# A change to a kernel

A Trainium2 kernel in Tile for eight cores. Each change is traced through the code before it is run; then its result is given, and at the end why.

## The inputs

From the reference program:

~~~python
D_MODEL = 1024
BATCH = 1
SEQ = 2048
DEPTH = 1
D_INNER = 2 * D_MODEL
GLA_WIDTH = D_INNER // 2
MLSTM_WIDTH = D_INNER - GLA_WIDTH
GLA_HEADS = 4
GLA_KEY_WIDTH = GLA_WIDTH // 2
GLA_DK = GLA_KEY_WIDTH // GLA_HEADS
GLA_DV = GLA_WIDTH // GLA_HEADS
GLA_GATE_RANK = 16
GLA_GATE_TAU = 16.0
MLSTM_HEADS = 4
MLSTM_DH = MLSTM_WIDTH // MLSTM_HEADS
QKV_BLOCK = 4
QKV_NBLOCKS = MLSTM_WIDTH // QKV_BLOCK
CONV_WIDTH = 4
CHUNK = 64
EPS = 1e-6
SPLIT_SIZES = (GLA_KEY_WIDTH, GLA_KEY_WIDTH, GLA_WIDTH, GLA_WIDTH, GLA_GATE_RANK, MLSTM_WIDTH, MLSTM_WIDTH)
PROJ_WIDTH = sum(SPLIT_SIZES)
kernel_name = "hymba_style_gla_mlstm_hybrid"
_first_inputs = setup_float32
_narrow_inputs = setup_float32
~~~

## The kernel

This version passes the check below. Parts that the changes do not touch are left out, as marked.

~~~python
import contextlib
import numpy as np
import concourse.bass as bass
import concourse.tile as tile
from concourse import mybir
from concourse.libnrt import (
    PhysicalAddress,
    get_dma_mask_from_physical,
    logical_to_physical_core_id,
)
BF = mybir.dt.bfloat16
F32 = mybir.dt.float32
I32 = mybir.dt.int32
ACT = mybir.ActivationFunctionType
OP = mybir.AluOpType
POOL = mybir.EngineType.Pool
GROUPS = [list(range(8))]
T = 1024
NT = 8
EPS = 1e-6
def input_shard_spec():
    return {}
def _const_tables():
    j = np.arange(128)[:, None]
    i = np.arange(128)[None, :]
    ident = (j == i).astype(np.float32)
    tri = (j <= i).astype(np.float32)
    pbias = np.where(j <= i, 0.0, 1e30).astype(np.float32)
    blk = (j // 4 == i // 4).astype(np.float32)
    ones = np.ones((128, 128), np.float32)
    cmask = np.full((128, 16), -1e30, np.float32)
    for m in range(16):
        cmask[m, :m] = 0.0
    cmask[16:, :] = 0.0
    sel7 = np.zeros((128, 128), np.float32)
    sel7[7, :] = 1.0
    common = np.concatenate([ident, tri, pbias, blk, ones, cmask, sel7], axis=1)
    half = np.zeros((2, 128, 9), np.float32)
    for f in range(2):
        half[f, :, 0] = f
        for c in range(8):
            half[f, f * 8 + c, 1 + c] = 1.0
    return common, half.reshape(256, 9)
def kernel(tc: tile.TileContext, ins: dict, outs: list) -> None:
    nc = tc.nc
    x, w_in, w_out = ins["x"][0], ins["w_in"], ins["w_out"]
    out = outs[0][0]
    common_np, half_np = _const_tables()
    common_d = nc.inline_tensor(common_np, name="ctab")
    half_d = nc.inline_tensor(half_np, name="htab")
    pid = nc.partition_id()
    h = pid // 2
    hf = pid % 2
    v, s, g, pe, sy = nc.vector, nc.scalar, nc.gpsimd, nc.tensor, nc.sync
    st = contextlib.ExitStack()
    with st:
        P = st.enter_context(tc.sbuf_pool(name="persist", bufs=1))
        W = st.enter_context(tc.sbuf_pool(name="work", bufs=2))
        J = st.enter_context(tc.sbuf_pool(name="junkp", bufs=2))
        F4 = st.enter_context(tc.sbuf_pool(name="f4", bufs=4))
        T2 = st.enter_context(tc.sbuf_pool(name="t2", bufs=6))
        W4 = st.enter_context(tc.sbuf_pool(name="w4", bufs=5))
        PA = st.enter_context(tc.psum_pool(name="pa", bufs=4))
        PB = st.enter_context(tc.psum_pool(name="pb", bufs=2))
        def bank(dt=F32):
            return PA.tile([128, 512 if dt == F32 else 1024], dt, tag="bank", name="bank")
        def two():
            return PB.tile([128, 2, 512], F32, tag="two", name="two")
        grecv = P.tile([128, 8, 16], F32, name="grecv")
        recvS = P.tile([128, 770], BF, name="recvS")
        orecv = [P.tile([128, 2, 8, 64], BF, name=f"orecv{r}") for r in range(4)]
        xall = P.tile([128, 8, 1024], BF, name="xall")
        uT = P.tile([128, 8, T], BF, name="uT")
        yrecv = [xall, uT]
        cc = st.enter_context(
            tc.collective(
                replica_groups=GROUPS,
                shared_outs=[grecv[:], recvS[:]] + [o[:] for o in orecv] + [xall[:], uT[:]],
                sems=8,
            )
        )
        xv = x[bass.ds(hf * 1024, 1024), :].rearrange("(t p) d -> p t d", p=128)
        sy.dma_start(out=xall[:, 0:1, :], in_=xv[:, 0:1, :])
        sy.dma_start(out=xall[:, 1:2, :], in_=xv[:, 1:2, :])
        sy.dma_start(out=xall[:, 2:4, :], in_=xv[:, 2:4, :])
        ident = P.tile([128, 128], F32, name="ident")
        s.dma_start(out=ident[:], in_=common_d[:, 0:128])
        vecb = P.tile([128, 25], BF, name="vecb")
        s.dma_start(out=vecb[:, 0:8], in_=ins["norm_g"][:].rearrange("(t p) -> p t", p=128))
        halo = J.tile([3, 1024], BF, tag="junk", name="halo")
        s.dma_start(out=halo[:], in_=x[bass.ds(hf * 1021, 3), :])
        htab = P.tile([128, 9], F32, name="htab_s")
        s.dma_start(out=htab[:], in_=half_d[bass.ds(hf * 128, 128), :])
        def wload(name, off, n):
            wt = (W4.tile([128, 8, n], BF, tag="w4", name=name) if n == 256
                  else T2.tile([128, 8, n], BF, tag="t2", name=name))
            sy.dma_start(out=wt[:], in_=w_in[:, bass.ds(off, n)].rearrange("(k p) n -> p k n", p=128))
            return wt
        wxm = wload("wxm", 3088 + h * 256, 256)
        sy.dma_start(out=xall[:, 4:6, :], in_=xv[:, 4:6, :])
        sy.dma_start(out=xall[:, 6:8, :], in_=xv[:, 6:8, :])
        for t in range(2):
            g.dma_start(out=vecb[:, 8 + t * 4 : 12 + t * 4],
                        in_=ins["conv_w"][:, bass.ds(h * 256 + t * 128, 128)].rearrange("k p -> p k"))
        for off, n, src in [
            (16, 2, ins["conv_b"][bass.ds(h * 256, 256)].rearrange("(t p) -> p t", p=128)),
            (18, 2, ins["mlstm_skip"][bass.ds(h * 256, 256)].rearrange("(t p) -> p t", p=128)),
            (20, 2, ins["mlstm_norm_g"][bass.ds(h, 1), :].rearrange("a (t p) -> p (a t)", p=128)),
            (22, 2, ins["gla_norm_g"][bass.ds(h, 1), :].rearrange("a (t p) -> p (a t)", p=128)),
            (24, 1, ins["b_gla_gate"][bass.ds(h * 128, 128)].rearrange("(t p) -> p t", p=128)),
        ]:
            g.dma_start(out=vecb[:, off : off + n], in_=src)
        bd4 = P.tile([128, 6, 4], BF, name="bd4")
        for q, nm in enumerate(("w_q_m", "w_k_m", "w_v_m")):
            g.dma_start(
                out=bd4[:, q * 2 : q * 2 + 2, :],
                in_=ins[nm][bass.ds(h * 64, 64), :, :]
                .rearrange("n d e -> (n d) e")
                .rearrange("(t p) e -> p t e", p=128),
            )
        ctab = P.tile([128, common_np.shape[1] - 128], F32, name="ctab_s")
        s.dma_start(out=ctab[:], in_=common_d[:, 128:])
        wg4 = P.tile([128, 2, 3, 2, 4], BF, name="wg4")
        for gi, nm in enumerate(("w_igate", "w_fgate")):
            for q in range(3):
                g.dma_start(
                    out=wg4[:, gi, q, :, :],
                    in_=ins[nm][bass.ds(q * 1024 + h * 256, 256), :].rearrange("(t p) e -> p t e", p=128),
                )
        bg = P.tile([128, 2], BF, name="bg")
        for gi, nm in enumerate(("b_igate", "b_fgate")):
            g.dma_start(out=bg[:, gi : gi + 1], in_=ins[nm][bass.ds(h, 1)].partition_broadcast(128))
        wup = P.tile([16, 128], BF, name="wup")
        g.dma_start(out=wup[:], in_=ins["w_gla_gate_up"][:, bass.ds(h * 128, 128)])
        wvr = W4.tile([128, 8, 272], BF, tag="w4", name="wvr")
        sy.dma_start(out=wvr[:, :, 256:272], in_=w_in[:, 3072:3088].rearrange("(k p) n -> p k n", p=128))
        sy.dma_start(out=wvr[:, :, 0:256],
                     in_=w_in[:, bass.ds(1024 + h * 256, 256)].rearrange("(k p) n -> p k n", p=128))
        wk = wload("wk", 512 + h * 128, 128)
        wzg = wload("wzg", 2048 + h * 256, 256)
        wzm = wload("wzm", 4112 + h * 256, 256)
        wq = wload("wq", h * 128, 128)
        wouts = P.tile([128, 16, 1024], BF, name="wouts")
        fg = P.tile([128, 1024], BF, name="fg")
        sy.dma_start(out=fg[:], in_=ins["final_norm_g"][:].partition_broadcast(128))
        for q in range(4):
            sy.dma_start(out=wouts[:, q * 4 : q * 4 + 4, :],
                         in_=w_out[q * 512 : (q + 1) * 512, :].rearrange("(k p) n -> p k n", p=128))
        trif = ctab[:, 0:128]
        pbias = ctab[:, 128:256]
        blkf = ctab[:, 256:384]
        onesf = ctab[:, 384:512]
        cmask = ctab[0:16, 512:528]
        sel7 = ctab[0:16, 528:656]
        idf = ident[:]
        flag = htab[:, 0:1]
        idb = P.tile([128, 128], BF, name="idb")
        v.tensor_copy(out=idb[:], in_=idf)
        trii = trif.bitcast(I32)
        epsb = P.tile([128, 1], F32, name="epsb")
        v.memset(epsb[:], EPS)
        oneb = P.tile([128, 1], F32, name="oneb")
        v.memset(oneb[:], 1.0)
        vec = P.tile([128, 25], F32, name="vec")
        v.tensor_copy(out=vec[:, 0:8], in_=vecb[:, 0:8])
        g.tensor_copy(out=vec[:, 8:25], in_=vecb[:, 8:25])
        ssq = P.tile([128, 9], F32, name="ssq")
        rstd = P.tile([128, 9], F32, name="rstd")
        hT = P.tile([128, 8, 3], BF, name="hT")
        def rms_stats(dst, src, n, t):
            junk = J.tile([128, 1024], BF, tag="junk", name="junk")
            if t % 2 == 0:
                s.activation(junk[0:n, :], src, ACT.Square, accum_out=dst)
            else:
                v.scalar_tensor_tensor(out=junk[0:n, :], in0=src, scalar=1.0, in1=src,
                                       op0=OP.mult, op1=OP.mult, accum_out=dst)
        def rstd_of(dst, src, inv_n, n=128):
            i = s.activation(dst, src, ACT.Sqrt, bias=epsb[0:n, :], scale=inv_n)
            v.reciprocal(out=dst, in_=dst)
            return i
        def transposes(t0):
            for t in (t0, t0 + 1):
                rms_stats(ssq[:, t : t + 1], xall[:, t, :], 128, t)
            last = rstd_of(rstd[:, t0 : t0 + 2], ssq[:, t0 : t0 + 2], 1.0 / 1024)
            for t in (t0, t0 + 1):
                eng = v if t % 2 == 0 else g
                eng.tensor_scalar(out=xall[:, t, :], in0=xall[:, t, :], scalar1=rstd[:, t : t + 1],
                                  scalar2=None, op0=OP.mult)
            for kk in range(2):
                bk = bank(BF)
                for k2 in range(4):
                    for t in range(2):
                        pe.transpose(bk[:, k2 * 256 + t * 128 : k2 * 256 + (t + 1) * 128],
                                     xall[:, t0 + t, (kk * 4 + k2) * 128 : (kk * 4 + k2 + 1) * 128], idb[:])
                for k2 in range(4):
                    k = kk * 4 + k2
                    dst = uT[:, k, t0 * 128 : t0 * 128 + 256]
                    src = bk[:, k2 * 256 : (k2 + 1) * 256]
                    if k2 % 2 == 0:
                        s.activation(dst, src, ACT.Copy, scale=vec[:, k : k + 1])
                    else:
                        v.tensor_scalar(out=dst, in0=src, scalar1=vec[:, k : k + 1], scalar2=None, op0=OP.mult)
            return last
        xmT = P.tile([128, 2, 3 + T], BF, name="xmT")
        cT = P.tile([128, 2, T], BF, name="cT")
        def xm_stage(n):
            for t in range(2):
                bk = bank()
                for k in range(8):
                    pe.matmul(bk[:], wxm[:, k, t * 128 : (t + 1) * 128], uT[:, k, n * 512 : (n + 1) * 512],
                              start=(k == 0), stop=(k == 7))
                v.tensor_copy(out=xmT[:, t, 3 + n * 512 : 3 + (n + 1) * 512], in_=bk[:])
        transposes(0)
        transposes(2)
        hn = J.tile([3, 1024], BF, tag="junk", name="hn")
        rms_stats(ssq[0:3, 8:9], halo[:], 3, 0)
        rstd_of(rstd[0:3, 8:9], ssq[0:3, 8:9], 1.0 / 1024, 3)
        v.tensor_scalar(out=hn[:], in0=halo[:], scalar1=rstd[0:3, 8:9], scalar2=flag[0:3, :],
                        op0=OP.mult, op1=OP.mult)
        hb = bank(BF)
        for k in range(8):
            pe.transpose(hb[:, k * 4 : k * 4 + 3], hn[:, k * 128 : (k + 1) * 128], idb[0:3, 0:3])
        v.tensor_tensor(out=hT[:], in0=hb[:, 0:32].rearrange("p (k c) -> p k c", c=4)[:, :, 0:3],
                        in1=vec[:, 0:8].unsqueeze(2).to_broadcast([128, 8, 3]), op=OP.mult)
        xm_stage(0)
        hps = bank()
        for t in range(2):
            for k in range(8):
                pe.matmul(hps[:, t * 4 : t * 4 + 3], wxm[:, k, t * 128 : (t + 1) * 128], hT[:, k, :],
                          start=(k == 0), stop=(k == 7))
        v.tensor_copy(out=xmT[:, :, 0:3], in_=hps[:, 0:8].rearrange("p (t c) -> p t c", c=4)[:, :, 0:3])
# ... lines 232 to 234 left out
        dg = P.tile([128, 2, 4, 128], BF, name="dg")
        for t in range(2):
            for k in range(4):
                g.tensor_scalar(out=dg[:, t, k, :], in0=idb[:], scalar1=vec[:, 8 + t * 4 + k : 9 + t * 4 + k],
                                scalar2=None, op0=OP.mult)
        bd = P.tile([128, 6, 128], BF, name="bd")
        for q in range(6):
            g.tensor_tensor(
                out=bd[:, q, :].rearrange("p (n e) -> p n e", e=4),
                in0=blkf.rearrange("p (n e) -> p n e", e=4),
                in1=bd4[:, q, :].unsqueeze(1).to_broadcast([128, 32, 4]), op=OP.mult)
        bdt_ps = bank(BF)
        for q in range(6):
            pe.transpose(bdt_ps[:, q * 128 : (q + 1) * 128], bd[:, q, :], idb[:])
        bdt = J.tile([128, 1024], BF, tag="junk", name="bdt")
        v.tensor_copy(out=bdt[:, 0:768], in_=bdt_ps[:, 0:768])
        def bdq(q):
            return bdt[:, q * 128 : (q + 1) * 128]
        wg_ps = bank()
        for t in range(2):
            pe.matmul(wg_ps[:, t * 8 : t * 8 + 8], bdq(t), wg4[:, :, 0, t, :], start=True, stop=False)
            pe.matmul(wg_ps[:, t * 8 : t * 8 + 8], bdq(2 + t), wg4[:, :, 1, t, :], start=False, stop=True)
            pe.matmul(wg_ps[:, 16 + t * 8 : 24 + t * 8], bdq(4 + t), wg4[:, :, 2, t, :], start=True, stop=True)
        for t in range(2):
            pe.matmul(wg_ps[:, 128 + t * 128 : 256 + t * 128], bdq(2 + t), bdq(t), start=True, stop=True)
        wgc = P.tile([128, 32], BF, name="wgc")
        v.tensor_copy(out=wgc[:], in_=wg_ps[:, 0:32])
        kq = P.tile([128, 2, 128], BF, name="kq")
        v.tensor_scalar(out=kq[:].rearrange("p t c -> p (t c)"), in0=wg_ps[:, 128:384], scalar1=1.0 / 16,
                        scalar2=None, op0=OP.mult)
        with tc.issue_after(last_sqrt.ins):
            for n in range(2):
                for t in range(2):
                    bk = bank()
                    for k in range(4):
                        pe.matmul(bk[:], dg[:, t, k, :], xmT[:, t, n * 512 + k : n * 512 + k + 512],
                                  start=(k == 0), stop=(k == 3))
                    s.activation(cT[:, t, n * 512 : (n + 1) * 512], bk[:], ACT.Silu, bias=vec[:, 16 + t : 17 + t])
        gps = bank()
        for c in range(NT):
            gsl = gps[:, c * 8 : c * 8 + 8]
            for t in range(2):
                pe.matmul(gsl, cT[:, t, c * 128 : (c + 1) * 128], wgc[:, t * 8 : t * 8 + 8], start=(t == 0), stop=False)
            for t in range(2):
                pe.matmul(gsl, xmT[:, t, 3 + c * 128 : 3 + (c + 1) * 128], wgc[:, 16 + t * 8 : 24 + t * 8],
                          start=False, stop=(t == 1))
        gpart = P.tile([128, 4, 2, 8, 2], F32, name="gpart")
        for a in range(2):
            v.tensor_copy(out=gpart[:, :, a, :, :],
                          in_=gps[:, 0:64].rearrange("p (c q e) -> p e c q", c=8, q=2))
        inc = cc.remote_dma_broadcast_einops(
            grecv[:], gpart[:].rearrange("p e a c q -> p (e a c q)"), remote_sem=cc.sems[0],
            rearrange="R p (S q) -> S p R q", sizes={"q": 16})
        cc.wait_inc(cc.sems[0], inc, acquire=[grecv[:]])
        vg = P.tile([128, NT, 256], BF, name="vg")
        rtok = P.tile([128, NT, 16], BF, name="rtok")
        for t in range(NT):
            bk = bank()
            for k in range(8):
                pe.matmul(bk[:, 0:272], uT[:, k, t * 128 : (t + 1) * 128], wvr[:, k, :],
                          start=(k == 0), stop=(k == 7))
            v.tensor_copy(out=rtok[:, t, :], in_=bk[:, 256:272])
# ... lines 297 to 300 left out
        rT = T2.tile([16, T], BF, tag="t2", name="rT")
        v.tensor_copy(out=rT[:], in_=rps[0:16, :])
        gsum = P.tile([128, 2, 8, 2], F32, name="gsum")
# ... lines 304 to 306 left out
        ia = P.tile([128, 16], F32, name="ia")
        zf = P.tile([128, 16], F32, name="zf")
# ... lines 309 to 311 left out
        nab = F4.tile([128, T + 16], F32, tag="f4", name="nab")
        zmn = F4.tile([128, T], F32, tag="f4", name="zmn")
        Sp = F4.tile([128, T], F32, tag="f4", name="Sp")
# ... lines 315 to 323 left out
        lf = P.tile([128, 16], F32, name="lf")
# ... lines 325 to 330 left out
        rf = P.tile([128, 9], F32, name="rf")
        v.tensor_copy(out=rf[:, 0:8], in_=Sp3[:, :, 63])
        v.tensor_copy(out=rf[:, 8:9], in_=Sp[:, T - 1 : T])
        df = F4.tile([128, T], F32, tag="f4", name="df")
        v.tensor_tensor(out=df[:].rearrange("p (c t) -> p c t", t=128), in0=Sp3,
                        in1=rf[:, 0:8].unsqueeze(2).to_broadcast([128, 8, 128]), op=OP.subtract)
        ke = T2.tile([128, T], BF, tag="t2", name="ke")
        s.activation(ke[:], df[:], ACT.Exp, scale=1.0 / 16)
        eg2 = P.tile([128, 16], F32, name="eg2")
# ... lines 340 to 344 left out
        qe = T2.tile([128, T], BF, tag="t2", name="qe")
        def proj(wt, col, dstfn):
            tw = two()
            for n in range(2):
                for k in range(8):
                    pe.matmul(tw[:, n, :], wt[:, k, col : col + 128], uT[:, k, n * 512 : (n + 1) * 512],
                              start=(k == 0), stop=(k == 7))
            dstfn(tw[:].rearrange("p n t -> p (n t)"))
        kg = P.tile([128, T], BF, name="kg")
        proj(wk, 0, lambda ps: v.tensor_tensor(out=kg[:], in0=ps, in1=ke[:], op=OP.mult))
        ktk = T2.tile([128, T], BF, tag="t2", name="ktk")
# ... lines 356 to 359 left out
        Q = P.tile([128, 2, 256], F32, name="Q")
        Rb = P.tile([128, 8, 256], BF, name="Rb")
        sendS = P.tile([128, 770], BF, name="sendS")
# ... lines 363 to 372 left out
        tot = P.tile([128, 16], F32, name="tot")
        v.tensor_copy(out=tot[:], in_=bps[:, 16:32])
        inc_ = P.tile([128, 16], F32, name="inc_")
        zero16 = P.tile([128, 16], F32, name="zero16")
        v.memset(zero16[:], 0.0)
        v.tensor_tensor_scan(out=inc_[:], data0=tot[:], data1=zero16[:], initial=0.0, op0=OP.add, op1=OP.add)
        Bt = P.tile([128, 16], F32, name="Bt")
        v.tensor_tensor(out=inc_[:], in0=inc_[:], in1=tot[:], op=OP.subtract)
        v.tensor_tensor(out=Bt[:], in0=bps[:, 0:16], in1=inc_[:], op=OP.add)
        gt = P.tile([128, 16], F32, name="gt")
# ... lines 383 to 385 left out
        cm = P.tile([16, 128], F32, name="cm")
        gT = P.tile([16, 128], F32, name="gT")
        v.tensor_copy(out=gT[:], in_=gtp[0:16, 0:128])
        v.tensor_tensor_scan(out=cm[:], data0=gT[:], data1=gT[:], initial=-1e30, op0=OP.max, op1=OP.max)
        dgm = P.tile([16, 16], F32, name="dgm")
# ... lines 391 to 393 left out
        off = P.tile([16, 16], F32, name="off")
        v.tensor_tensor(out=off[:], in0=cps[0:16, 0:16], in1=cmask, op=OP.add)
        om = P.tile([16, 1], F32, name="om")
        v.tensor_reduce(out=om[:], in_=off[:], axis=mybir.AxisListType.X, op=OP.max)
        Mx = P.tile([16, 128], F32, name="Mx")
# ... lines 399 to 402 left out
        mt = P.tile([128, 16], F32, name="mt")
        v.tensor_tensor(out=mt[:], in0=Bt[:], in1=mtp[:, 0:16], op=OP.add)
        Mp = P.tile([128, 9], F32, name="Mp")
# ... lines 406 to 412 left out
        def own(name, src):
            d = P.tile([128, 8], F32, name=name + "d")
            o = P.tile([128, 8], F32, name=name)
            v.tensor_tensor(out=d[:], in0=src[:, 8:16], in1=src[:, 0:8], op=OP.subtract)
            v.scalar_tensor_tensor(out=o[:], in0=d[:], scalar=flag, in1=src[:, 0:8], op0=OP.mult, op1=OP.add)
            return o
        gow = own("gow", gt)
        mow = own("mow", mt)
        mex = P.tile([128, 4, 8], F32, name="mex")
# ... lines 422 to 431 left out
        vm = P.tile([128, NT, 257], BF, name="vm")
        g.memset(vm[:, :, 256:257], 1.0)
        for t2 in range(4):
# ... lines 435 to 441 left out
        C = P.tile([128, 2, 2, 257], F32, name="C")
        Cb = P.tile([128, 8, 2, 257], BF, name="Cb")
        for c in range(8):
            bk = bank()
            for d in range(2):
                pe.matmul(bk[:, d * 128 : (d + 1) * 128], cT[:, d, c * 128 : (c + 1) * 128], kq[:, d, :],
                          start=True, stop=True)
            km = W.tile([128, 256], BF, tag="km", name="km")
            s.activation(km[:], bk[:, 0:256], ACT.Copy, scale=wkx[:, c : c + 1])
            for d in range(2):
                bk = bank()
                pe.matmul(bk[:, 0:257], km[:, d * 128 : (d + 1) * 128], vm[:, c, :], start=True, stop=True)
                nx = (c + 1) % 2
                if c == 0:
                    s.copy(C[:, nx, d, :], bk[:, 0:257])
                else:
                    dst = C[:, nx, d, :] if c < 7 else sendS[:, 256 + d * 257 : 256 + (d + 1) * 257]
                    v.scalar_tensor_tensor(out=dst, in0=C[:, c % 2, d, :], scalar=dec[:, c : c + 1],
                                           in1=bk[:, 0:257], op0=OP.mult, op1=OP.add)
                if c < 7:
                    g.tensor_copy(out=Cb[:, c + 1, d, :], in_=C[:, nx, d, :])
        rs = cc.sems[1]
        for arm in tc.SwitchCoreId([POOL], n=512):
            ph = logical_to_physical_core_id((arm.logical ^ 1) % 128, arm.node_id_4, trn_type="TRN2")
            pa = PhysicalAddress.from_phys(ph)
            cc.remote_dma(recvS[:], sendS[:], remote_sem=rs, pid=pa.pnc, routing_id=arm.pa.rid,
                          dma_engine_mask=0xFFFF)
        cc.wait_inc(rs, 16, acquire=[recvS[:]])
        last_exp = s.activation(qe[:], df[:], ACT.Exp, scale=-1.0 / 16)
        qg = P.tile([128, T], BF, name="qg")
        proj(wq, 0, lambda ps: v.scalar_tensor_tensor(
            out=qg[:], in0=ps, scalar=128.0 ** -0.5, in1=qe[:], op0=OP.mult, op1=OP.mult))
        wi = F4.tile([128, 8, 128], F32, tag="f4", name="wi")
        v.tensor_tensor(out=wi[:], in0=mb3, in1=Mp[:, 0:8].unsqueeze(2).to_broadcast([128, 8, 128]), op=OP.subtract)
        E = F4.tile([128, 8, 128], F32, tag="f4", name="E")
        for c in range(8):
            v.scalar_tensor_tensor(out=E[:, c, :], in0=mb3[:, c, :], scalar=gow[:, c : c + 1], in1=pbias,
                                   op0=OP.subtract, op1=OP.max)
        wib = T2.tile([128, T], BF, tag="t2", name="wib")
        s.activation(wib[:], wi[:].rearrange("p c t -> p (c t)"), ACT.Exp, scale=-1.0)
        Eb = P.tile([128, 8, 128], BF, name="Eb")
        last_exp = s.activation(Eb[:], E[:], ACT.Exp, scale=-1.0)
        qw = W4.tile([128, 2, T], BF, tag="w4", name="qw")
        for c in range(2):
            v.tensor_tensor(out=qw[:, c, :], in0=cT[:, c, :], in1=wib[:], op=OP.mult)
        szT = P.tile([128, 4, T], BF, name="szT")
        for c in range(4):
            proj(wzg if c < 2 else wzm, (c % 2) * 128, lambda ps: s.copy(szT[:, c, :], ps))
        with tc.issue_after(last_exp.ins):
            for c in range(4):
                s.activation(szT[:, c, :], szT[:, c, :], ACT.Silu)
        kmT = W4.tile([128, 2, T], BF, tag="w4", name="kmT")
        for d in range(2):
            tw = two()
            for n in range(2):
                pe.matmul(tw[:, n, :], kq[:, d, :], cT[:, d, n * 512 : (n + 1) * 512], start=True, stop=True)
            s.copy(kmT[:, d, :], tw[:].rearrange("p n t -> p (n t)"))
        xres = W4.tile([128, 2, 1024], BF, tag="w4", name="xres")
        for r in range(2):
            for a in range(2):
                sy.dma_start(out=xres[a * 64 : (a + 1) * 64, r, :],
                             in_=x[bass.ds(pid * 64 + (a * 1024 + r * 512), 64), :])
        sc = W4.tile([128, 2, T], BF, tag="w4", name="sc")
        for c in range(2):
            g.tensor_scalar(out=sc[:, c, :], in0=cT[:, c, :], scalar1=vec[:, 18 + c : 19 + c], scalar2=None, op0=OP.mult)
        stg = P.tile([128, 8, 128], BF, name="stg")
        g.memset(stg[:], 0.0)
        ini = P.tile([128, 770], BF, name="ini")
        v.tensor_scalar(out=ini[:], in0=recvS[:], scalar1=flag, scalar2=None, op0=OP.mult)
        for c in range(8):
            if c == 0:
                g.tensor_scalar(out=Rb[:, 0, :], in0=ini[:, 0:256], scalar1=injg[:, 0:1], scalar2=None, op0=OP.mult)
            else:
                tg = W.tile([128, 256], BF, tag="tg", name="tg")
                g.tensor_scalar(out=tg[:], in0=ini[:, 0:256], scalar1=injg[:, c : c + 1], scalar2=None, op0=OP.mult)
                g.tensor_tensor(out=Rb[:, c, :], in0=Rb[:, c, :], in1=tg[:], op=OP.add)
        for c in range(8):
# ... lines 519 to 521 left out
            else:
                tm = W.tile([128, 514], BF, tag="tm", name="tm")
                s.activation(tm[:], ini[:, 256:770], ACT.Copy, scale=injm[:, c : c + 1])
                v.tensor_tensor(out=cb, in0=cb, in1=tm[:], op=OP.add)
        oT = [T2.tile([128, 2, 512], BF, tag="t2", name=f"oT{r}") for r in range(4)]
        yout = [None, None]
        def cs(c):
            return slice(c * 128, (c + 1) * 128)
        def gla_pair(pr):
            c0 = pr * 2
            sp = bank()
            for i in range(2):
                pe.matmul(sp[:, i * 128 : (i + 1) * 128], kg[:, cs(c0 + i)], qg[:, cs(c0 + i)], start=True, stop=True)
            v.copy_predicated(out=stg[:, c0 : c0 + 2, :], mask=trii.unsqueeze(1).to_broadcast([128, 2, 128]),
                              data=sp[:, 0:256].rearrange("p (c t) -> p c t", c=2))
            og = bank()
            ss = W.tile([128, 2], F32, tag="ssg", name="ssg")
            on = W.tile([128, 2, 256], BF, tag="on", name="on")
            for i in range(2):
# ... lines 541 to 543 left out
                j1 = W.tile([128, 256], BF, tag="j1", name="j1")
# ... lines 545 to 557 left out
        def mlstm_pair(pr):
# ... lines 559 to 564 left out
            sm = W.tile([128, 2, 128], BF, tag="sm", name="sm")
# ... lines 566 to 568 left out
            ss = W.tile([128, 2], F32, tag="ssm", name="ssm")
            dn = W.tile([128, 2], F32, tag="dn", name="dn")
            on = W.tile([128, 2, 256], BF, tag="on", name="on")
            for i in range(2):
# ... lines 573 to 576 left out
                j1 = W.tile([128, 256], BF, tag="j1", name="j1")
# ... lines 578 to 592 left out
            tmp = W.tile([128, 2, 256], BF, tag="tmp", name="tmp")
# ... lines 594 to 597 left out
            v.tensor_tensor(out=oT[2 + r][:, :, o2 : o2 + 256], in0=tmp[:], in1=szT[:, 2:4, tsl], op=OP.mult)
        def exchange(q):
            rs = cc.sems[2 + q]
            inc = cc.remote_dma_broadcast_einops(
                orecv[q][:], oT[q][:], remote_sem=rs, rearrange="R p c (S t) -> S p c R t", sizes={"t": 64})
            cc.wait_inc(rs, inc, acquire=[orecv[q][:]])
        def outmm(q, acc):
            for n in range(2):
                for hh in range(4):
                    for c in range(2):
                        row = (q // 2) * 8 + hh * 2 + c
                        pe.matmul(acc[:, n, :], orecv[q][:, c, 2 * hh : 2 * hh + 2, :].rearrange("p a t -> p (a t)"),
                                  wouts[:, row, n * 512 : (n + 1) * 512],
                                  start=(hh == 0 and c == 0), stop=(hh == 3 and c == 1))
        yacc = [None, None]
        def outproj_gla(r):
            acc = two()
            outmm(r, acc)
            yacc[r] = F4.tile([128, 1024], F32, tag="f4", name=f"yacc{r}")
            for n in range(2):
                v.tensor_tensor(out=yacc[r][:, n * 512 : (n + 1) * 512], in0=acc[:, n, :],
                                in1=xres[:, r, n * 512 : (n + 1) * 512], op=OP.add)
        def outproj_mlstm(r):
            acc = two()
            outmm(2 + r, acc)
            y = F4.tile([128, 1024], F32, tag="f4", name="y")
            yo = T2.tile([128, 1024], BF, tag="t2", name=f"yout{r}")
            ys = W.tile([128, 4], F32, tag="ys", name="ys")
            for n in range(2):
                sl = slice(n * 512, (n + 1) * 512)
                v.tensor_tensor(out=y[:, sl], in0=acc[:, n, :], in1=yacc[r][:, sl], op=OP.add)
                jj = W.tile([128, 512], BF, tag="jj", name="jj")
# ... lines 630 to 633 left out
            s.activation(yo[:, 0:512], yacc[r][:, 0:512], ACT.Copy, scale=ys[:, 3:4])
            v.tensor_scalar(out=yo[:, 512:1024], in0=yacc[r][:, 512:1024], scalar1=ys[:, 3:4], scalar2=None, op0=OP.mult)
            yout[r] = yo
        def gather(r):
            yo = yout[r]
            rs = cc.sems[6 + r]
            base = out[r * 512 : r * 512 + 1, :]
            for a in range(2):
                row = a * 1024 + r * 512
                sy.dma_start(out=out[row : row + 64, :], in_=yo[a * 64 : (a + 1) * 64, :])
            for arm in tc.SwitchCoreId([POOL], n=512):
                rk = arm.logical % 8
                b0 = arm.logical - rk
                phs = [logical_to_physical_core_id((b0 + i) % 128, arm.node_id_4, trn_type="TRN2") for i in range(8)]
                masks = [get_dma_mask_from_physical(phs[i], phs[0]) for i in range(8)]
                if rk == 0:
                    cc.wait_inc(rs, sum(bin(m).count("1") for m in masks[1:]), acquire=[yrecv[r][:]])
                else:
                    pa = PhysicalAddress.from_phys(phs[0])
                    for R in (rk,):
                        cc.remote_dma(yrecv[r][:, R, :], yo[:], remote_sem=rs, pid=pa.pnc,
                                      routing_id=arm.pa.rid, dma_engine_mask=masks[rk])
            for a in range(2):
                row = a * 1024 + r * 512
                sy.dma_start(
                    out=out[row + 64 : row + 512, :].rearrange("(c t) d -> t c d", t=64),
                    in_=yrecv[r][a * 64 : (a + 1) * 64, 1:8, :])
        for pr in range(4):
            gla_pair(pr)
# ... lines 663 to 677 left out
~~~

## The check

Each version is built for the chip and then run in the instruction-level simulator with its race detector on. The run must end, and the outputs must be finite and agree with the reference within bounds. A version can fail by a data race, a semaphore race, a deadlock, NaN or inf, wrong values, a read of memory that it has not written, or a refusal by the build. The simulator fills memory that was never written with NaN and refuses most reads of bytes that still belong to an earlier tile. Tile gives a tile its slot at its first write; tiles of one tag take their slots in the order in which the code first writes them, while other ready work may be reordered; a deadlock over slots is found when the kernel is built.

## Change 1, to the kernel above

~~~diff
--- before.py
+++ after.py
@@ -34,7 +34,7 @@
     cmask[16:, :] = 0.0
     sel7 = np.zeros((128, 128), np.float32)
     sel7[7, :] = 1.0
-    common = np.concatenate([ident, tri, pbias, blk, ones, cmask, sel7], axis=1)
+    common = np.concatenate([ident, blk, tri, pbias, ones, cmask, sel7], axis=1)
     half = np.zeros((2, 128, 9), np.float32)
     for f in range(2):
         half[f, :, 0] = f
@@ -56,10 +56,10 @@
     with st:
         P = st.enter_context(tc.sbuf_pool(name="persist", bufs=1))
         W = st.enter_context(tc.sbuf_pool(name="work", bufs=2))
-        J = st.enter_context(tc.sbuf_pool(name="junkp", bufs=2))
+        J = st.enter_context(tc.sbuf_pool(name="junkp", bufs=1))
         F4 = st.enter_context(tc.sbuf_pool(name="f4", bufs=4))
         T2 = st.enter_context(tc.sbuf_pool(name="t2", bufs=6))
-        W4 = st.enter_context(tc.sbuf_pool(name="w4", bufs=5))
+        X4 = st.enter_context(tc.sbuf_pool(name="x4", bufs=4))
         PA = st.enter_context(tc.psum_pool(name="pa", bufs=4))
         PB = st.enter_context(tc.psum_pool(name="pb", bufs=2))
         def bank(dt=F32):
@@ -69,47 +69,41 @@
         grecv = P.tile([128, 8, 16], F32, name="grecv")
         recvS = P.tile([128, 770], BF, name="recvS")
         orecv = [P.tile([128, 2, 8, 64], BF, name=f"orecv{r}") for r in range(4)]
-        xall = P.tile([128, 8, 1024], BF, name="xall")
+        xp = [X4.tile([128, 2, 1024], BF, tag="x4", name=f"x{i}") for i in range(4)]
         uT = P.tile([128, 8, T], BF, name="uT")
-        yrecv = [xall, uT]
+        wbuf = P.tile([128, 8192], BF, name="wbuf")
+        yrecv = [wbuf[:].rearrange("p (r d) -> p r d", r=8), uT[:]]
         cc = st.enter_context(
             tc.collective(
                 replica_groups=GROUPS,
-                shared_outs=[grecv[:], recvS[:]] + [o[:] for o in orecv] + [xall[:], uT[:]],
+                shared_outs=[grecv[:], recvS[:]] + [o[:] for o in orecv] + [wbuf[:], uT[:]],
                 sems=8,
             )
         )
         xv = x[bass.ds(hf * 1024, 1024), :].rearrange("(t p) d -> p t d", p=128)
-        sy.dma_start(out=xall[:, 0:1, :], in_=xv[:, 0:1, :])
-        sy.dma_start(out=xall[:, 1:2, :], in_=xv[:, 1:2, :])
-        sy.dma_start(out=xall[:, 2:4, :], in_=xv[:, 2:4, :])
-        ident = P.tile([128, 128], F32, name="ident")
-        s.dma_start(out=ident[:], in_=common_d[:, 0:128])
+        sy.dma_start(out=xp[0][:, 0:1, :], in_=xv[:, 0:1, :])
+        sy.dma_start(out=xp[0][:, 1:2, :], in_=xv[:, 1:2, :])
+        sy.dma_start(out=xp[1][:], in_=xv[:, 2:4, :])
+        ident = P.tile([128, 256], F32, name="ident")
+        s.dma_start(out=ident[:], in_=common_d[:, 0:256])
         vecb = P.tile([128, 25], BF, name="vecb")
         s.dma_start(out=vecb[:, 0:8], in_=ins["norm_g"][:].rearrange("(t p) -> p t", p=128))
-        halo = J.tile([3, 1024], BF, tag="junk", name="halo")
+        halo = T2.tile([3, 1024], BF, tag="t2", name="halo")
         s.dma_start(out=halo[:], in_=x[bass.ds(hf * 1021, 3), :])
         htab = P.tile([128, 9], F32, name="htab_s")
         s.dma_start(out=htab[:], in_=half_d[bass.ds(hf * 128, 128), :])
-        def wload(name, off, n):
-            wt = (W4.tile([128, 8, n], BF, tag="w4", name=name) if n == 256
-                  else T2.tile([128, 8, n], BF, tag="t2", name=name))
-            sy.dma_start(out=wt[:], in_=w_in[:, bass.ds(off, n)].rearrange("(k p) n -> p k n", p=128))
-            return wt
-        wxm = wload("wxm", 3088 + h * 256, 256)
-        sy.dma_start(out=xall[:, 4:6, :], in_=xv[:, 4:6, :])
-        sy.dma_start(out=xall[:, 6:8, :], in_=xv[:, 6:8, :])
+        def wload(wt, off, n):
+            sy.dma_start(out=wt, in_=w_in[:, bass.ds(off, n)].rearrange("(k p) n -> p k n", p=128))
+        wxm = P.tile([128, 8, 256], BF, name="wxm")
+        wload(wxm[:], 3088 + h * 256, 256)
+        sy.dma_start(out=xp[2][:], in_=xv[:, 4:6, :])
+        sy.dma_start(out=xp[3][:], in_=xv[:, 6:8, :])
+        ctab = P.tile([128, common_np.shape[1] - 256], F32, name="ctab_s")
+        sy.dma_start(out=ctab[:], in_=common_d[:, 256:])
         for t in range(2):
-            g.dma_start(out=vecb[:, 8 + t * 4 : 12 + t * 4],
+            s.dma_start(out=vecb[:, 8 + t * 4 : 12 + t * 4],
                         in_=ins["conv_w"][:, bass.ds(h * 256 + t * 128, 128)].rearrange("k p -> p k"))
-        for off, n, src in [
-            (16, 2, ins["conv_b"][bass.ds(h * 256, 256)].rearrange("(t p) -> p t", p=128)),
-            (18, 2, ins["mlstm_skip"][bass.ds(h * 256, 256)].rearrange("(t p) -> p t", p=128)),
-            (20, 2, ins["mlstm_norm_g"][bass.ds(h, 1), :].rearrange("a (t p) -> p (a t)", p=128)),
-            (22, 2, ins["gla_norm_g"][bass.ds(h, 1), :].rearrange("a (t p) -> p (a t)", p=128)),
-            (24, 1, ins["b_gla_gate"][bass.ds(h * 128, 128)].rearrange("(t p) -> p t", p=128)),
-        ]:
-            g.dma_start(out=vecb[:, off : off + n], in_=src)
+        s.dma_start(out=vecb[:, 16:18], in_=ins["conv_b"][bass.ds(h * 256, 256)].rearrange("(t p) -> p t", p=128))
         bd4 = P.tile([128, 6, 4], BF, name="bd4")
         for q, nm in enumerate(("w_q_m", "w_k_m", "w_v_m")):
             g.dma_start(
@@ -118,28 +112,37 @@
                 .rearrange("n d e -> (n d) e")
                 .rearrange("(t p) e -> p t e", p=128),
             )
-        ctab = P.tile([128, common_np.shape[1] - 128], F32, name="ctab_s")
-        s.dma_start(out=ctab[:], in_=common_d[:, 128:])
-        wg4 = P.tile([128, 2, 3, 2, 4], BF, name="wg4")
+        wg4 = P.tile([128, 2, 2, 3, 4], BF, name="wg4")
         for gi, nm in enumerate(("w_igate", "w_fgate")):
-            for q in range(3):
+            for t in range(2):
                 g.dma_start(
-                    out=wg4[:, gi, q, :, :],
-                    in_=ins[nm][bass.ds(q * 1024 + h * 256, 256), :].rearrange("(t p) e -> p t e", p=128),
+                    out=wg4[:, gi, t, :, :],
+                    in_=ins[nm][:, :].rearrange("(q c) e -> c q e", q=3)[bass.ds(h * 256 + t * 128, 128), :, :],
                 )
+        for off, n, src in [
+            (24, 1, ins["b_gla_gate"][bass.ds(h * 128, 128)].rearrange("(t p) -> p t", p=128)),
+            (18, 2, ins["mlstm_skip"][bass.ds(h * 256, 256)].rearrange("(t p) -> p t", p=128)),
+            (20, 2, ins["mlstm_norm_g"][bass.ds(h, 1), :].rearrange("a (t p) -> p (a t)", p=128)),
+            (22, 2, ins["gla_norm_g"][bass.ds(h, 1), :].rearrange("a (t p) -> p (a t)", p=128)),
+        ]:
+            g.dma_start(out=vecb[:, off : off + n], in_=src)
         bg = P.tile([128, 2], BF, name="bg")
         for gi, nm in enumerate(("b_igate", "b_fgate")):
             g.dma_start(out=bg[:, gi : gi + 1], in_=ins[nm][bass.ds(h, 1)].partition_broadcast(128))
         wup = P.tile([16, 128], BF, name="wup")
         g.dma_start(out=wup[:], in_=ins["w_gla_gate_up"][:, bass.ds(h * 128, 128)])
-        wvr = W4.tile([128, 8, 272], BF, tag="w4", name="wvr")
-        sy.dma_start(out=wvr[:, :, 256:272], in_=w_in[:, 3072:3088].rearrange("(k p) n -> p k n", p=128))
-        sy.dma_start(out=wvr[:, :, 0:256],
-                     in_=w_in[:, bass.ds(1024 + h * 256, 256)].rearrange("(k p) n -> p k n", p=128))
-        wk = wload("wk", 512 + h * 128, 128)
-        wzg = wload("wzg", 2048 + h * 256, 256)
-        wzm = wload("wzm", 4112 + h * 256, 256)
-        wq = wload("wq", h * 128, 128)
+        wvr = wbuf[:, 0:2176].rearrange("p (k n) -> p k n", k=8)
+        wk = wbuf[:, 2176:3200].rearrange("p (k n) -> p k n", k=8)
+        wzg = wbuf[:, 3200:5248].rearrange("p (k n) -> p k n", k=8)
+        wzm = wbuf[:, 5248:7296].rearrange("p (k n) -> p k n", k=8)
+        v.memset(wbuf[:, 7296:8192], 0.0)
+        wq = T2.tile([128, 8, 128], BF, tag="t2", name="wq")
+        wload(wvr[:, :, 256:272], 3072, 16)
+        wload(wvr[:, :, 0:256], 1024 + h * 256, 256)
+        wload(wk, 512 + h * 128, 128)
+        wload(wzg, 2048 + h * 256, 256)
+        wload(wzm, 4112 + h * 256, 256)
+        wload(wq[:], h * 128, 128)
         wouts = P.tile([128, 16, 1024], BF, name="wouts")
         fg = P.tile([128, 1024], BF, name="fg")
         sy.dma_start(out=fg[:], in_=ins["final_norm_g"][:].partition_broadcast(128))
@@ -148,11 +151,11 @@
                          in_=w_out[q * 512 : (q + 1) * 512, :].rearrange("(k p) n -> p k n", p=128))
         trif = ctab[:, 0:128]
         pbias = ctab[:, 128:256]
-        blkf = ctab[:, 256:384]
-        onesf = ctab[:, 384:512]
-        cmask = ctab[0:16, 512:528]
-        sel7 = ctab[0:16, 528:656]
-        idf = ident[:]
+        onesf = ctab[:, 256:384]
+        cmask = ctab[0:16, 384:400]
+        sel7 = ctab[0:16, 400:528]
+        idf = ident[:, 0:128]
+        blkf = ident[:, 128:256]
         flag = htab[:, 0:1]
         idb = P.tile([128, 128], BF, name="idb")
         v.tensor_copy(out=idb[:], in_=idf)
@@ -161,14 +164,17 @@
         v.memset(epsb[:], EPS)
         oneb = P.tile([128, 1], F32, name="oneb")
         v.memset(oneb[:], 1.0)
+        warm = P.tile([128, 1], F32, name="warm")
+        s.activation(warm[:], oneb[:], ACT.Sqrt)
         vec = P.tile([128, 25], F32, name="vec")
         v.tensor_copy(out=vec[:, 0:8], in_=vecb[:, 0:8])
-        g.tensor_copy(out=vec[:, 8:25], in_=vecb[:, 8:25])
+        v.tensor_copy(out=vec[:, 8:18], in_=vecb[:, 8:18])
+        g.tensor_copy(out=vec[:, 18:25], in_=vecb[:, 18:25])
         ssq = P.tile([128, 9], F32, name="ssq")
         rstd = P.tile([128, 9], F32, name="rstd")
         hT = P.tile([128, 8, 3], BF, name="hT")
         def rms_stats(dst, src, n, t):
-            junk = J.tile([128, 1024], BF, tag="junk", name="junk")
+            junk = J.tile([128, 1024], BF, tag=f"junk{t % 2}", name="junk")
             if t % 2 == 0:
                 s.activation(junk[0:n, :], src, ACT.Square, accum_out=dst)
             else:
@@ -180,18 +186,17 @@
             return i
         def transposes(t0):
             for t in (t0, t0 + 1):
-                rms_stats(ssq[:, t : t + 1], xall[:, t, :], 128, t)
+                rms_stats(ssq[:, t : t + 1], xp[t // 2][:, t % 2, :], 128, t)
             last = rstd_of(rstd[:, t0 : t0 + 2], ssq[:, t0 : t0 + 2], 1.0 / 1024)
             for t in (t0, t0 + 1):
-                eng = v if t % 2 == 0 else g
-                eng.tensor_scalar(out=xall[:, t, :], in0=xall[:, t, :], scalar1=rstd[:, t : t + 1],
-                                  scalar2=None, op0=OP.mult)
+                v.tensor_scalar(out=xp[t // 2][:, t % 2, :], in0=xp[t // 2][:, t % 2, :], scalar1=rstd[:, t : t + 1],
+                                scalar2=None, op0=OP.mult)
             for kk in range(2):
                 bk = bank(BF)
                 for k2 in range(4):
                     for t in range(2):
                         pe.transpose(bk[:, k2 * 256 + t * 128 : k2 * 256 + (t + 1) * 128],
-                                     xall[:, t0 + t, (kk * 4 + k2) * 128 : (kk * 4 + k2 + 1) * 128], idb[:])
+                                     xp[t0 // 2][:, t, (kk * 4 + k2) * 128 : (kk * 4 + k2 + 1) * 128], idb[:])
                 for k2 in range(4):
                     k = kk * 4 + k2
                     dst = uT[:, k, t0 * 128 : t0 * 128 + 256]
@@ -212,7 +217,7 @@
                 v.tensor_copy(out=xmT[:, t, 3 + n * 512 : 3 + (n + 1) * 512], in_=bk[:])
         transposes(0)
         transposes(2)
-        hn = J.tile([3, 1024], BF, tag="junk", name="hn")
+        hn = T2.tile([3, 1024], BF, tag="t2", name="hn")
         rms_stats(ssq[0:3, 8:9], halo[:], 3, 0)
         rstd_of(rstd[0:3, 8:9], ssq[0:3, 8:9], 1.0 / 1024, 3)
         v.tensor_scalar(out=hn[:], in0=halo[:], scalar1=rstd[0:3, 8:9], scalar2=flag[0:3, :],
@@ -235,26 +240,26 @@
         dg = P.tile([128, 2, 4, 128], BF, name="dg")
         for t in range(2):
             for k in range(4):
-                g.tensor_scalar(out=dg[:, t, k, :], in0=idb[:], scalar1=vec[:, 8 + t * 4 + k : 9 + t * 4 + k],
+                v.tensor_scalar(out=dg[:, t, k, :], in0=idb[:], scalar1=vec[:, 8 + t * 4 + k : 9 + t * 4 + k],
                                 scalar2=None, op0=OP.mult)
         bd = P.tile([128, 6, 128], BF, name="bd")
         for q in range(6):
-            g.tensor_tensor(
+            (v if q in (4, 5) else g).tensor_tensor(
                 out=bd[:, q, :].rearrange("p (n e) -> p n e", e=4),
                 in0=blkf.rearrange("p (n e) -> p n e", e=4),
                 in1=bd4[:, q, :].unsqueeze(1).to_broadcast([128, 32, 4]), op=OP.mult)
         bdt_ps = bank(BF)
         for q in range(6):
             pe.transpose(bdt_ps[:, q * 128 : (q + 1) * 128], bd[:, q, :], idb[:])
-        bdt = J.tile([128, 1024], BF, tag="junk", name="bdt")
+        bdt = T2.tile([128, 1024], BF, tag="t2", name="bdt")
         v.tensor_copy(out=bdt[:, 0:768], in_=bdt_ps[:, 0:768])
         def bdq(q):
             return bdt[:, q * 128 : (q + 1) * 128]
         wg_ps = bank()
         for t in range(2):
-            pe.matmul(wg_ps[:, t * 8 : t * 8 + 8], bdq(t), wg4[:, :, 0, t, :], start=True, stop=False)
-            pe.matmul(wg_ps[:, t * 8 : t * 8 + 8], bdq(2 + t), wg4[:, :, 1, t, :], start=False, stop=True)
-            pe.matmul(wg_ps[:, 16 + t * 8 : 24 + t * 8], bdq(4 + t), wg4[:, :, 2, t, :], start=True, stop=True)
+            pe.matmul(wg_ps[:, t * 8 : t * 8 + 8], bdq(t), wg4[:, :, t, 0, :], start=True, stop=False)
+            pe.matmul(wg_ps[:, t * 8 : t * 8 + 8], bdq(2 + t), wg4[:, :, t, 1, :], start=False, stop=True)
+            pe.matmul(wg_ps[:, 16 + t * 8 : 24 + t * 8], bdq(4 + t), wg4[:, :, t, 2, :], start=True, stop=True)
         for t in range(2):
             pe.matmul(wg_ps[:, 128 + t * 128 : 256 + t * 128], bdq(2 + t), bdq(t), start=True, stop=True)
         wgc = P.tile([128, 32], BF, name="wgc")
@@ -481,7 +486,7 @@
         s.activation(wib[:], wi[:].rearrange("p c t -> p (c t)"), ACT.Exp, scale=-1.0)
         Eb = P.tile([128, 8, 128], BF, name="Eb")
         last_exp = s.activation(Eb[:], E[:], ACT.Exp, scale=-1.0)
-        qw = W4.tile([128, 2, T], BF, tag="w4", name="qw")
+        qw = X4.tile([128, 2, T], BF, tag="x4", name="qw")
         for c in range(2):
             v.tensor_tensor(out=qw[:, c, :], in0=cT[:, c, :], in1=wib[:], op=OP.mult)
         szT = P.tile([128, 4, T], BF, name="szT")
@@ -490,18 +495,18 @@
         with tc.issue_after(last_exp.ins):
             for c in range(4):
                 s.activation(szT[:, c, :], szT[:, c, :], ACT.Silu)
-        kmT = W4.tile([128, 2, T], BF, tag="w4", name="kmT")
+        kmT = X4.tile([128, 2, T], BF, tag="x4", name="kmT")
         for d in range(2):
             tw = two()
             for n in range(2):
                 pe.matmul(tw[:, n, :], kq[:, d, :], cT[:, d, n * 512 : (n + 1) * 512], start=True, stop=True)
             s.copy(kmT[:, d, :], tw[:].rearrange("p n t -> p (n t)"))
-        xres = W4.tile([128, 2, 1024], BF, tag="w4", name="xres")
+        xres = X4.tile([128, 2, 1024], BF, tag="x4", name="xres")
         for r in range(2):
             for a in range(2):
                 sy.dma_start(out=xres[a * 64 : (a + 1) * 64, r, :],
                              in_=x[bass.ds(pid * 64 + (a * 1024 + r * 512), 64), :])
-        sc = W4.tile([128, 2, T], BF, tag="w4", name="sc")
+        sc = X4.tile([128, 2, T], BF, tag="x4", name="sc")
         for c in range(2):
             g.tensor_scalar(out=sc[:, c, :], in0=cT[:, c, :], scalar1=vec[:, 18 + c : 19 + c], scalar2=None, op0=OP.mult)
         stg = P.tile([128, 8, 128], BF, name="stg")
@@ -647,7 +652,7 @@
                 phs = [logical_to_physical_core_id((b0 + i) % 128, arm.node_id_4, trn_type="TRN2") for i in range(8)]
                 masks = [get_dma_mask_from_physical(phs[i], phs[0]) for i in range(8)]
                 if rk == 0:
-                    cc.wait_inc(rs, sum(bin(m).count("1") for m in masks[1:]), acquire=[yrecv[r][:]])
+                    cc.wait_inc(rs, sum(bin(m).count("1") for m in masks[1:]), acquire=[yrecv[r]])
                 else:
                     pa = PhysicalAddress.from_phys(phs[0])
                     for R in (rk,):
~~~

### Trace

1. The diff, in order.
- `common` is reordered to ident, blk, tri, pbias, ones, cmask, sel7.
- Pool `J` goes to bufs=1. `W4` (5 slots) goes, and `X4` (4 slots) comes.
- `xall` becomes four tiles `xp[0..3]`, tag x4. `wbuf` [128, 8192] BF is new, is in `shared_outs`, and backs `yrecv[0]`.
- `ident` is 256 wide and `ctab` 528 wide. `halo`, `hn` and `bdt` move to tag t2.
- `wxm` becomes persistent. `wvr`, `wk`, `wzg` and `wzm` become views of `wbuf`; its tail is memset. `wq` stays in t2.
- `conv_w` and `conv_b` move to the scalar queue. `wg4` is laid out as (gi, t, q, e).
- The `vec` copy is split in three. A `warm` Sqrt is added. Junk tags become `junk0` and `junk1`.
- The scaling of x, `dg`, and `bd` for q = 4, 5 move to vector.
- `qw`, `kmT`, `xres` and `sc` use tag x4. `acquire` takes `yrecv[r]` directly.

2. Table columns. The new starts are ident 0, blk 128, tri 256, pbias 384, ones 512, cmask 640, sel7 656, with the end at 784. `ctab` loads `common_d[:, 256:]`, so subtracting 256 gives tri 0, pbias 128, ones 256, cmask 384:400, sel7 400:528. The slices say exactly this. `blkf = ident[:, 128:256]` is covered by the load of `common_d[:, 0:256]`. All six views match.

3. Does space grow? Old bytes per partition: W4 5 x 4352 = 21760, plus xall 16384, makes 38144. New bytes: X4 4 x 4096 = 16384, wbuf 16384, wxm 4096, making 36864. The junk space is 4096 in both (two slots, or two tags of one). `ident` gains 512 and `ctab` loses 512; `warm` is one small column. The sum falls.

4. Slots of x4. First writes are x0, x1, x2, x3 (DMA), then `qw`, `kmT`, `xres`, `sc`: eight tiles on four slots. `qw` needs x0 free, and its last reader is a transpose in `transposes(0)`. `sc` needs x3, whose readers belong to the stage for t0 = 6, in left-out lines 232 to 234. That stage contains `last_sqrt`, and the second half of the convolution needs its `uT` columns. None of its steps needs `qw` or a later x4 tile. The four late tiles occupy four slots with no fifth requester, so no cycle forms.

5. Slots of t2, six of them. In code order of first writes: `halo`, `wq`, `hn`, `bdt`, `rT`, `ke` fill all six. `ktk` is seventh, and `halo` is done after `hn` is formed. `qe` is first written at its late Exp, after `ktk`; `hn` is free after the eight `hb` transposes. `wib` is next, and `bdt` is free after the `wg_ps` matmuls. Then come `oT0` to `oT3`: `rT`, `ke` (last read in `proj(wk...)`), `wq` (last read in `proj(wq...)`) and `ktk` or `qe` all have their last uses earlier in code. The two `yout` tiles make six with the four `oT`. Could `wq` block anything? Its load takes a free slot at once, and its readers, the matmuls of `proj(wq...)`, need no `qe`; only their evacuation does, and `qe` takes a slot freed without `wq`. No wait returns to itself.

6. Junk with one slot per tag. `rms_stats` with even t writes `junk0` on scalar only, and with odd t `junk1` on vector only. The halo call passes t = 0 and writes `junk[0:3]`. Each reuse is by the same engine after its previous write, and nobody reads junk. `hn` and `bdt` no longer compete here.

7. Indices of x. For t0 = 0: `xp[0][:, 0]` and `xp[0][:, 1]`. For t0 = 2: t = 2, 3 give `xp[1][:, 0/1]`. For t0 = 6: `xp[3][:, 0/1]`. The transposes read `xp[t0 // 2][:, t, ...]` with t in 0, 1. The loads write tiles (0,1), (2,3), (4,5), (6,7) to those same places. `xp[1][:]` is [128, 2, 1024], as is `xv[:, 2:4, :]`.

8. `wg4`. The source view `(q c) e -> c q e` with q = 3 has c = 1024. The element at c = h*256 + t*128 + p is row q*1024 + h*256 + t*128 + p, the same row as before. Destination `wg4[:, gi, t, :, :]` is [128, 3, 4], equal to the source. The matmuls read `wg4[:, :, t, q, :]`, shape [128, 2, 4], 8 columns in order gi, e. The columns of `wg_ps` and the start flags are unchanged, so the accumulation is the same.

9. `wbuf` layout. `wvr` is 8*272 = 2176 columns, 0:2176. `wk` is 1024, to 3200. `wzg` is 2048, to 5248. `wzm` is 2048, to 7296. The memset covers 7296:8192. The two `wvr` loads cover n = 256:272 and 0:256, and `w_in` offsets 3072, 1024, 512, 2048, 4112 match the old ones. Is any byte unwritten? The last DMA of `gather` reads `yrecv[r][..., 1:8, :]` on every core, including those that receive nothing; for r = 0 that reads `wbuf` columns 1024:8192. Weights plus `v.memset(wbuf[:, 7296:8192], 0.0)` fill them all. Nothing unwritten is read.

10. Can a peer overwrite core 0's `wbuf` while its weights are still being read? A peer sends `yo` of r = 0 only after `outproj_mlstm(0)`, which reads `orecv[2]` after `cc.wait_inc` counts all senders, core 0 included. Core 0 sends `oT[2]` only after `in1=szT[:, 2:4, tsl]` was read. That `szT` comes from `proj(wzm)` through `s.copy`, over full T, so both halves of the `wzm` reads are finished.

11. The remaining `wbuf` readers: `wzg` is read before `wzm` in the code, and its `szT` rows 0, 1 presumably gate `oT[0]`, in the left-out lines of `gla_pair`. A reorder of these projections is possible in principle. However, the `szT` c = 0, 1 evacuations share the `two` tag with c = 2, 3, whose slots are taken in code order: c = 2 waits until c = 0 or c = 1 is released, c = 3 until two of those three are. So the `wzg` reads likely end before c = 3 is evacuated. `wk` uses the same tag earlier still, and `wvr` feeds `rtok` for all eight t, from which `rT`, `Sp`, `df` and `qe` follow. The Trainium skill's tensor page, "TensorE: Matmul & The Clock Gate", says matmuls complete in program order. The memset sits at the head of vector's FIFO, far before `oT[2]`. The weight DMAs are waited for by the matmuls that read them. The overwrite comes after every local access.

12. `acquire=[yrecv[r]]`. `yrecv[0]` is a rearranged view covering all of `wbuf`; `yrecv[1]` is `uT[:]`. `yrecv[r][:, R, :]` is 1024 columns at R*1024, shape [128, 1024], equal to `yo`. The view is contiguous and inside a listed shared buffer.

13. `vec` and the queues. Columns 8:18 are written in `vecb` by scalar-queue DMAs (8:16 conv_w, 16:18 conv_b) and copied by vector. Columns 18:25 come from four gpsimd DMAs (24, 18:20, 20:22, 22:24). All 25 columns have a writer. The DMA page of the Trainium skill ties casts to gpsimd; would `conv_w` need one? `x`, `norm_g` and `w_in` already go uncast into BF tiles on the scalar and sync queues, so the inputs are most likely bf16. That leaves a small doubt, since the dtype of `conv_w` is not printed.

14. Moved compute. `dg` on vector reads `idb` and a [128,1] fp32 scalar, all SBUF from partition 0. `bd` on vector has two SBUF inputs, both starting at partition 0, so the different-quadrant hazard does not arise. `warm` reads `oneb` after its memset and has no reader; Sqrt stays in use by `rstd_of` afterwards.

15. Weighing. No certain fault emerged. The riskiest new access is the remote write of `yrecv[0]` over the weights in core 0's `wbuf`; it is closed by the wait on `orecv[2]`, reached through `in1=szT[:, 2:4, tsl]`. The non-receiving cores' read is closed by the memset. Residual doubts are the input dtype on the scalar queue and the rearranged view given to `acquire`. The forecast is that the version passes.

Verdict before the run: it passes the check (chance of passing: 82 in 100).

### Result

The version passed the check.

## Why change 1 passed

A near version read memory that it had not written, or went out of bounds:

~~~text
concourse.bass_interp.WorkerFailure: Worker process crashed during simulation: 2 (exit code 1), 3 (exit code 1), 4 (exit code 1), 5 (exit code 1), 7 (exit code 1)
Worker 2 raised RuntimeError: Attempt to read data for sbuf tensor wbuf_136 (id: 17) accessed memory that's partially uninitialized
(The other workers' errors are in this exception's `raised`, and on stderr.)
~~~

From that version to this one:

~~~diff
--- before.py
+++ after.py
@@ -136,4 +136,5 @@
         wzg = wbuf[:, 3200:5248].rearrange("p (k n) -> p k n", k=8)
         wzm = wbuf[:, 5248:7296].rearrange("p (k n) -> p k n", k=8)
+        v.memset(wbuf[:, 7296:8192], 0.0)
         wq = T2.tile([128, 8, 128], BF, tag="t2", name="wq")
         wload(wvr[:, :, 256:272], 3072, 16)
~~~

The easiest place to break was the unwritten tail of `wbuf`. The closing DMA of `gather`, `in_=yrecv[r][a * 64 : (a + 1) * 64, 1:8, :]`, stands after the arms and so runs on every core. For r = 0 it reads `wbuf` columns 1024:8192. Only rank 0 receives data there; other ranks read what their own code wrote. The weights end at 5248 + 2048 = 7296, leaving 896 columns to `v.memset(wbuf[:, 7296:8192], 0.0)`.

The near version differs by that line alone, and its message names `wbuf_136` as "partially uninitialized" on worker 2. The message does not name the reading DMA, but this one is the only printed access that reads `wbuf` past column 7296. The rule comes from the message and the check: never-written bytes may as a rule not be read by such a DMA. The passing kernel before was protected because `xall` was filled completely by the x loads.

The remote overwrite on rank 0 holds too. By the settled tool facts, `exchange(2)` is a push that all eight senders must complete (16 counts), and this core's later accesses to `orecv[2]` wait. A peer's `yo` needs that data. Rank 0's share needs `szT[:, 2:4, tsl]`, which follows the `wzm` reads. The zeros only satisfy the checker: the non-receiving ranks store leftover weights in the other columns, and the version still passes. The effect on a chip is not run.

The trace in hindsight. Step 9 decided it: it found that cores "that receive nothing" still read columns 1024:8192, and that the memset supplies 7296:8192. Recounted, 2176 + 1024 + 2048 + 2048 = 7296. Steps 4, 5 and 11 rest partly on left-out lines: the later transposes, the uses of `rT` and `ktk`, and the "presumably" for `oT[0]` in `gla_pair`. Step 13 guessed at input dtypes. The result settles, for build and simulator, the dtype doubt on the scalar queue and the rearranged view in `acquire=[yrecv[r]]`; it settles nothing about the chip.

To carry over. When a receive buffer is rebuilt from a tile that used to be fully loaded, add up the columns the new local contents write, and compare them with what a read outside the core arms covers on cores that receive nothing.
